# A change to a kernel

A Trainium2 kernel in Tile. Each change is traced through the code before it is run; then its result is given, and at the end why.

## The inputs

From the reference program:

~~~python
D_MODEL = 1024
BATCH = 1
SEQ = 512
DEPTH = 1
DEC_BATCH = 8
DEC_SEQ = 8
PAST_LEN = 4096
PAGE_SIZE = 128
HEAD_DIM = 64
D_RWKV = D_MODEL // 2
N_RWKV_HEADS = D_RWKV // HEAD_DIM
D_CONV = D_MODEL // 4
CONV_WIDTH = 31
D_XATTN = D_MODEL // 4
N_XATTN_HEADS = 4
XATTN_HEAD_DIM = D_XATTN // N_XATTN_HEADS
N_MEM = 256
LORA_DECAY = 64
LORA_A = 64
LORA_G = 160
D_SHIFT = 3 * D_RWKV + LORA_DECAY + LORA_A + LORA_G
N_BRANCH = 3
D_IN = D_SHIFT + 2 * D_CONV + D_XATTN + N_BRANCH * D_MODEL
D_FF = 2816
RMS_EPS = 1e-6
LN_EPS = 1e-5
GN_EPS = 64e-5
kernel_name = 'hybrid_rwkv7_conformer_conv_memxattn_macaron_step'
_first_inputs = setup_inputs
_narrow_inputs = setup_inputs
~~~

The reference program's inputs, by name, type and shape:

~~~text
x_prompt: float32 [1, 512, 1024]
mem_prompt: float32 [1, 256, 1024]
x_sample: float32 [8, 8, 1024]
state_wkv: float32 [1, 8, 8, 64, 64]
state_shift: float32 [1, 8, 1824]
state_conv: float32 [1, 8, 30, 256]
cache_mem_k: float32 [1, 8, 256, 4, 64]
cache_mem_v: float32 [1, 8, 256, 4, 64]
ffn1_norm: float32 [1, 1024]
ffn1_w_up: float32 [1, 1024, 5632]
ffn1_w_down: float32 [1, 2816, 1024]
mix_norm: float32 [1, 1024]
w_in: float32 [1, 1024, 5664]
mu_shift: float32 [1, 1824]
w0: float32 [1, 512]
w_decay_up: float32 [1, 64, 512]
a0: float32 [1, 512]
w_a_up: float32 [1, 64, 512]
w_g_up: float32 [1, 160, 512]
k_k: float32 [1, 512]
k_a: float32 [1, 512]
r_k: float32 [1, 8, 64]
gn_g: float32 [1, 512]
gn_b: float32 [1, 512]
w_rwkv_out: float32 [1, 512, 1024]
glu_b: float32 [1, 512]
conv_w: float32 [1, 31, 256]
conv_b: float32 [1, 256]
conv_ln_g: float32 [1, 256]
conv_ln_b: float32 [1, 256]
w_conv_out: float32 [1, 256, 1024]
w_mem_kv: float32 [1, 1024, 512]
w_xattn_out: float32 [1, 256, 1024]
w_o: float32 [1, 1024, 1024]
ffn2_norm: float32 [1, 1024]
ffn2_w_up: float32 [1, 1024, 5632]
ffn2_w_down: float32 [1, 2816, 1024]
final_norm: float32 [1024]
~~~

## The kernel

This version passes the check below. Parts that the changes do not touch are left out, as marked.

~~~python
from contextlib import ExitStack
import concourse.bass as bass
import concourse.tile as tile
from concourse import mybir
F32 = mybir.dt.float32
F32R = mybir.dt.float32r
AF = mybir.ActivationFunctionType
ALU = mybir.AluOpType
AX = mybir.AxisListType
PSUM = bass.MemoryType.PSUM
DRAM = bass.MemoryType.DRAM
D = 1024
SEQ = 512
NB = 8
TS = 8
N = SEQ + NB * TS
H = N // 2
FF = 2816
NF = FF // 128
FGROUPS = (6, 4, 4, 4, 4)
PLAIN = 5
NORMED = 1
ROOMS = (8, 9, 10, 11, 12, 0, 1, 2, 3, 4, 8, 9, 10, 11, 5, 6, 7, 0, 8, 9, 10, 11)
PLAN = ("A0 P0 I0 Y3 G0 P1 J0 I1 Y3 X1 J1 B0 X3 P2 I2 Y2 X2 P3 J2 X2 I3 C0 Z2 J3 B2 Z4 L0 Z2")
PADN = 8 * 65 + 8 * 9
GRP = 11
NPROB = 36
_COLS = {}
_NCOL = 0
# ... lines 30 to 34 left out
_CC = {"ident": 0, "ones": 128, "bd": 256, "cen": 384, "mp": 512, "ms": 640, "bm": 768, "eye": 776}
_NCC = 776 + GRP * 32
def _q8(t, q):
    return t.rearrange("p (b q) -> p b q", q=q)
class _Builder:
    def __init__(self, tc, a, dbg=None):
        self.tc, self.a, self.nc = tc, a, tc.nc
        self.V, self.A, self.T, self.G = tc.nc.vector, tc.nc.scalar, tc.nc.tensor, tc.nc.gpsimd
        self.dma = tc.nc.sync.dma_start
        self.store = tc.nc.sync.dma_start
        self.made, self.ya = {}, {}
        self.dbg = dbg or (lambda name, t: None)
    def par(self, name, i=0, rows=128):
        c = _COLS[name] + i
        return self.pv[:rows, c:c + 1]
    def con(self, name, w=128):
        return self.cst[:, _CC[name]:_CC[name] + w]
    def weight_pools(self, E=None, raw=0, split=0):
        self.wps, self.wqs, self.nw, self.nq = [self.wp] * 2, [self.wq] * 3, 0, 0
        if E:
            self.wps += [E(self.tc.tile_pool(name="we", bufs=raw, side="right"))] * raw
            self.wqs += [E(self.tc.tile_pool(name="wf", bufs=split, side="right"))] * split
    def wtile(self):
        self.nw += 1
        return self.wps[self.nw % len(self.wps)].tile([128, 1024], F32, name="w")
    def wparts(self):
        self.nq += 1
        return [self.wqs[self.nq % len(self.wqs)].tile([128, 512], F32R, name="w" + t) for t in "hl"]
    def wload(self, src, n, cap=512):
        w = self.wtile()[:, :n]
        self.dma(w if len(src.shape) == 2 else w.rearrange("p (j c) -> p j c", j=src.shape[1]), src)
        parts = []
        for c in range(0, n, cap):
            x = w[:, c:min(c + cap, n)]
            hl = [t[:, :x.shape[1]] for t in self.wparts()]
            self.split(hl[0], hl[1], x)
            parts.append(hl)
        return lambda i, a, b: parts[a // cap][i][:, a % cap:(b - 1) % cap + 1]
    def split(self, hi, lo, x):
        self.A.copy(hi, x)
        self.V.tensor_tensor(lo, x, hi.bitcast(F32), ALU.subtract)
    def bank(self, tag="p"):
        return self.ps[tag].tile([128, 512], F32, name=tag, tag=tag)
    def mm3(self, p, w, x, n, h, m=128):
        c = slice(h * H, (h + 1) * H)
        for k in range(n):
            self.mm3k(p, w(0, k * m, (k + 1) * m), w(1, k * m, (k + 1) * m), x[k], c, k, n)
    def mm3k(self, p, wh, wl, x, c, k, n):
        for i, (l, r) in enumerate(((wh, 0), (wh, 1), (wl, 0))):
            self.T.matmul(p, l, x[r][:, c], start=k == 0 and i == 0, stop=k == n - 1 and i == 2)
    def proj(self, src, x, n=8, m=128):
        w = self.wload(src, n * m, 512 // m * m)
        ps = []
        for h in range(2):
            p = self.bank()[:m, :H]
            self.mm3(p, w, x, n, h, m)
            ps.append((slice(h * H, (h + 1) * H), p))
        return ps
    def full(self, tag, *ops):
        for h in range(2):
            c = slice(h * H, (h + 1) * H)
            p = self.bank(tag)[:, :H]
            for i, (l, r) in enumerate(ops):
                self.T.matmul(p, l, r[:, c], start=i == 0, stop=i == len(ops) - 1)
            yield c, p
    def sums(self, tag, ops, sel, c):
        w = sel.shape[1]
        b = self.blocks(c)
        p = self.bank(tag)[:, :len(b) * w]
        for i, (o, _) in enumerate(b):
            for q, t in enumerate(ops):
                self.T.matmul(p[:, i * w:(i + 1) * w], t[:, o:o + 128], sel, start=q == 0, stop=q == len(ops) - 1)
        return p
    def spread(self, tag, r, c=slice(0, N)):
        b = self.blocks(c)
        for i0 in range(0, len(b), 4):
            d = slice(b[i0][0] + b[i0][1], b[i0:i0 + 4][-1][0] + 128)
            p = self.bank(tag)[:, :d.stop - d.start]
            for i, (o, f) in enumerate(b[i0:i0 + 4], i0):
                self.T.matmul(p[:, o + f - d.start:o + 128 - d.start], r[f:, i], self.con("ident")[f:, f:],
                              start=True, stop=True)
            yield d, p
    def heads(self, t, r):
        t = t.rearrange("p (b c) -> p b c", c=64)
        self.A.copy(t, r.unsqueeze(2).broadcast_to([128, 10, 64]))
        return t.rearrange("p (b h) c -> p b (h c)", h=2)
    @staticmethod
    def blocks(c):
        n = (c.stop - c.start) // 128
        b = [(c.start + 128 * i, 0) for i in range(n)]
        if (c.stop - c.start) % 128:
            b.append((c.stop - 128, c.start + 128 * (n + 1) - c.stop))
        return b
    def busy(self, l, r, n):
        p = self.bank()[:, :r.shape[1]]
        for _ in range(n):
            self.tc.keep_in_program_order(self.T.matmul(p, l, r, start=True, stop=True))
    def build(self):
        tc, a = self.tc, self.a
        with ExitStack() as st:
            E = st.enter_context
            cp = E(tc.tile_pool(name="cp", bufs=1))
            self.wp = E(tc.tile_pool(name="wp", bufs=2))
            self.wq = E(tc.tile_pool(name="wq", bufs=3))
            self.xp = E(tc.tile_pool(name="xp", bufs=1))
            dr = E(tc.tile_pool(name="dr", bufs=1, space=DRAM))
            self.dr2 = E(tc.tile_pool(name="dr2", bufs=2, space=DRAM))
            self.pv = cp.tile([128, _NCOL], F32, name="pv")
            self.cst = cp.tile([128, _NCC], F32, name="cst")
            self.eps = cp.tile([128, 2], F32, name="eps")
            self.omu = cp.tile([128, 15], F32, name="omu")
            self.oka = cp.tile([128, 4], F32, name="oka")
            self.d_x1 = [dr.tile([128, N], F32, name=f"d_x1{i}") for i in range(8)]
            self.d_mb = [dr.tile([128, N], F32, name=f"d_mb{i}") for i in range(8)]
            self.d_g0 = [dr.tile([128, N], F32, name=f"d_g0{i}") for i in range(8)]
            self.d_ya = [dr.tile([128, N], F32, name=f"d_ya{i}") for i in range(4)]
            self.d_w = [dr.tile([128, N], F32, name=f"d_w{i}") for i in range(4)]
            self.d_a = [dr.tile([128, N], F32, name=f"d_a{i}") for i in range(4)]
            self.d_gt = [dr.tile([128, N], F32, name=f"d_gt{i}") for i in range(4)]
            s_mem = ExitStack()
            mp = s_mem.enter_context(tc.tile_pool(name="mem", bufs=1))
            with ExitStack() as sf:
                F = sf.enter_context
                self.psum(F, p=8)
                x1p = F(tc.tile_pool(name="x1", bufs=1))
                fp = F(tc.tile_pool(name="f1", bufs=2))
                hp = F(tc.tile_pool(name="h1", bufs=1))
                self.strassen_pools(F)
                self.weight_pools(F, 2, 1)
                x = [x1p.tile([128, N], F32, name=f"x{k}") for k in range(8)]
                idle = fp.tile([128, H], F32, name="m1")[:, :128]
# ... lines 166 to 193 left out
            R = lambda name, bufs=1, st=sr: st.enter_context(tc.tile_pool(name=name, bufs=bufs, side="right"))
# ... lines 195 to 202 left out
            self.b1 = sb.enter_context(tc.tile_pool(name="b1", bufs=1))
            B = lambda name, bufs=1: sl.enter_context(tc.tile_pool(name=name, bufs=bufs))
# ... lines 205 to 209 left out
            for step in PLAN.split():
# ... lines 211 to 230 left out
                else:
                    self.conv(cv, us)
                    s_cv.close()
                    bp = sr.enter_context(tc.tile_pool(name="bp", bufs=1, side="right"))
# ... lines 235 to 241 left out
            x2p = E(tc.tile_pool(name="x2", bufs=1, side="right"))
            x = [x2p.tile([128, N], F32, name=f"x2{k}") for k in range(8)]
            fp = E(tc.tile_pool(name="f2", bufs=2, side="right"))
            with tc.tile_pool(name="mg", bufs=1) as mg, tc.tile_pool(name="mt", bufs=4) as mt:
                self.merge(x, mg, mt)
            sb.close()
            with tc.tile_pool(name="h2", bufs=1) as hp, ExitStack() as sf:
# ... lines 249 to 251 left out
    def padded(t):
        return _q8(t[:, :520], 65), _q8(t[:, 520:592], 9)
    def psum(self, E, **bufs):
        self.ps = {t: E(self.tc.tile_pool(name="ps" + t, bufs=n, space=PSUM)) for t, n in bufs.items()}
    def strassen_pools(self, F):
        self.xe = F(self.tc.tile_pool(name="xe", bufs=1))
        self.sp = F(self.tc.tile_pool(name="sp", bufs=4))
    def xg(self):
        return [[self.xp.tile([128, N], F32R, name=f"x{2 * k + i}") for i in range(2)] for k in range(8)]
    def rstd(self, fp, ss, c):
        q = self.sums("p", [ss], self.con("ones", 1), c)
        t = fp.tile([128, 5], F32, name="rt", bufs=2)[:, :q.shape[1]]
        self.V.tensor_scalar(t, q, 1.0 / D, 1e-6, ALU.mult, ALU.add)
        self.A.activation(t, t, AF.Sqrt)
        self.V.reciprocal(t, t)
        return t
    def rows(self, t, c, r=None):
        for d, p in self.spread("p", t.unsqueeze(2).broadcast_to([128, t.shape[1], 128]), c):
            if r is None:
                return p
            self.A.copy(r[:, d.start - c.start:d.stop - c.start], p)
        return r
    def sumsq(self, fp, ss, x, k, s):
        if k == 0:
            self.A.activation(ss[:, s], x[:, s], AF.Square)
        else:
            sq = fp.tile([128, N], F32, name="t1")
            self.A.activation(sq[:, s], x[:, s], AF.Square)
            self.V.tensor_tensor(ss[:, s], ss[:, s], sq[:, s], ALU.add)
    def operands(self, x, g, r, p):
        V = self.V
        t = self.sp.tile([128, 4, H], F32, name="n", bufs=NORMED)
# ... lines 284 to 286 left out
        two = lambda: self.sp.tile([128, N], F32, name="p").rearrange("p (i c) -> p i c", c=H)
        t13, t24 = two(), two()
        ops = {}
        def part(names, src):
            o = self.xe.tile([128, len(names), 2, H], F32R, name=names[0] + str(p))
            self.split(o[:, :, 0], o[:, :, 1], src)
            ops.update((n, o[:, i]) for i, n in enumerate(names))
# ... lines 294 to 301 left out
    def raws(self, wu, f):
        w = [self.wtile() for _ in range(2)]
        for m in range(2):
            self.dma(w[m], wu[2 * f + m])
        return w
    def strassen(self, fp, w, xs):
        V, A = self.V, self.A
        a11, a12, a21, a22 = (t.rearrange("p (k e c) -> p k e c", e=2, c=128)[:, :, e, :] for t in w for e in range(2))
        def total(u, v):
            s = self.sp.tile([128, N], F32, name="p")[:, :512].rearrange("p (k c) -> p k c", c=128)
            V.tensor_tensor(s, u, v, ALU.add)
            return s
        def product(p, src, b, first):
            hl = self.wparts()
            v = [t.rearrange("p (k c) -> p k c", c=128) for t in hl]
            self.split(v[0], v[1], src)
            for k in range(4):
                c = slice(128 * k, 128 * k + 128)
                for q, (l, o) in enumerate(((0, 0), (0, 1), (1, 0))):
                    self.T.matmul(p, hl[l][:, c], xs[k][b][:, o], start=first and k == 0 and q == 0,
                                  stop=k == 3 and q == 2, skip_group_check=True)
        pa, pb, pc = (self.bank()[:, :H] for _ in range(3))
        m1 = fp.tile([128, H], F32, name="m1")
        t1, t2 = (fp.tile([128, N], F32, name=n) for n in ("t1", "t2"))
# ... lines 326 to 343 left out
    def ffn(self, x, hp, fp, g, wu, wd, done, raw=None, mid=None, kv=()):
        V, A = self.V, self.A
        room = lambda s: [(self.xp if s < 8 else hp).tile([128, N], F32R, name=f"x{2 * s + i}") for i in range(2)]
        xg = self.xg()
        rn = fp.tile([128, N], F32, name="rn", bufs=1)
        c = slice(0, N)
        r = [rn[:, h * H:(h + 1) * H] for h in range(2)]
        for k in range(8):
# ... lines 352 to 355 left out
            if raw:
                if k == 0:
                    pre = [[(slice(h * H, (h + 1) * H), self.bank()[:, :H]) for h in range(2)] for _ in range(3)]
                hl = self.xe.tile([128, 2, 2, H], F32R, name=("t1", "b11")[k // 4] + str(k % 4))
# ... lines 360 to 379 left out
        def plain(f):
            t1, t2 = (fp.tile([128, N], F32, name=n) for n in ("t1", "t2"))
            for i, t in enumerate((t1, t2)):
                for (c, q), ri in zip(up(2 * f + i), r):
                    V.tensor_tensor(t[:, c], q, ri, ALU.mult)
                if i == 0:
                    A.activation(t1, t1, AF.Silu)
            return hidden(f, t1, t2)
        def down(m, h, f0):
            for c, p in self.proj(wd[m, :, f0 * 128:(f0 + len(h)) * 128], h, len(h)):
                V.scalar_tensor_tensor(x[m][:, c], p, 0.5, x[m][:, c], ALU.mult, ALU.add)
        def hidden(f, t1, t2):
            hj = room(ROOMS[f])
            V.tensor_tensor(t2, t2, t1, ALU.mult)
            self.split(hj[0], hj[1], t2)
            return hj
        first, xs = [], []
# ... lines 397 to 419 left out
        for m in range(8):
            o = self.xe.tile([128, 2, 2, H], F32R, name=("t1", "b11")[m // 4] + str(m % 4))
# ... lines 422 to 425 left out
        ss = self.sp.tile([128, N], F32, name="p")
# ... lines 427 to 453 left out
    def mem_load(self, mp):
        self.m = [self.xe.tile([128, 2, H], F32R, name=f"b22{k}")[:, :, :256] for k in range(4)]
        self.m += [self.xe.tile([128, 2, 2, H], F32R, name=f"t2{k}")[:, 0, :, :256] for k in range(4)]
        for j in range(2):
            w = self.wtile().rearrange("p (k t) -> p k t", k=4)
            self.dma(w, self.a["mem"][:, 4 * j:4 * j + 4, :])
            for k in range(4):
                t = self.m[4 * j + k]
                self.split(t[:, 0], t[:, 1], w[:, k])
        self.kv0 = mp.tile([128, 4, 256], F32, name="kv0")
    def mem_k(self):
        m = self.m
        for c in range(2):
            w = self.wload(self.a["wk"][c], 1024)
            p = self.bank()[:, :256]
            for k in range(8):
                self.mm3k(p, w(0, k * 128, (k + 1) * 128), w(1, k * 128, (k + 1) * 128), [m[k][:, 0], m[k][:, 1]],
                          slice(0, 256), k, 8)
            self.A.copy(self.kv0[:, c, :], p)
        self.dma(self.a["memk"], self.kv0[:, :2, :])
# ... lines 474 to 487 left out
    def mem_keep(self, kv):
        self.kT = kv.tile([128, 2, 2, 256], F32, name="kT")
        self.vm = kv.tile([128, 2, 256], F32, name="vm")
        self.G.memset(self.kT, 0.0)
        for h in range(2):
            o = slice(64 * h, 64 * h + 64)
            self.A.copy(self.kT[o, :, h, :], self.kv0[o, :2, :])
        self.A.copy(self.vm, self.kv0[:, 2:, :])
    def mix_norm(self, x, fp, s, r):
        if s.start == 0:
            self.xn = self.xg()
        for k in range(8):
            self.dma(self.d_x1[k][:, s], x[k][:, s])
            t = fp.tile([128, N], F32, name="t2")[:, :H]
            self.V.scalar_tensor_tensor(t, x[k][:, s], self.par("gm", k), r, ALU.mult, ALU.mult)
            self.split(self.xn[k][0][:, s], self.xn[k][1][:, s], t)
    def shifted(self, m, out, zp):
        V, A = self.V, self.A
        rows = 96 if m == 14 else 128
        p = self.proj(self.a["w14"] if m == 14 else self.a["win"][m], self.xn, 8, rows)
        self.z.reverse()
        z = self.z[0][:rows]
# ... lines 510 to 515 left out
        t = zp.tile([128, SEQ + 9 * NB], F32, name="zt")[:rows]
        A.activation(t, z[:, :SEQ + 9 * NB], AF.Copy, scale=self.par("mu", m, rows))
        om = self.omu[:rows, m:m + 1]
        V.scalar_tensor_tensor(out[:, :SEQ], z[:, 1:1 + SEQ], om, t[:, :SEQ], ALU.mult, ALU.add)
        V.scalar_tensor_tensor(_q8(out[:, SEQ:], 8), zs[:, :, 1:9], om, _q8(t[:, SEQ:], 9)[:, :, 1:9], ALU.mult, ALU.add)
    def lora(self, lp):
        a = self.a
        self.ssh = lp.tile([128, 15, NB], F32, name="ssh")
        self.sho = lp.tile([128, 15, 9], F32, name="sho")
        self.G.memset(self.sho[:, 14, :], 0.0)
        self.dma(self.ssh, a["ssh"])
        aux = lp.tile([128, 600], F32, name="aux")
        self.t11 = aux[64:96, :N].rearrange("p (h c t) -> p h c t", h=2, c=9)
        self.zz = aux[96:128, :16 * 33].rearrange("p (h c t) -> p h c t", h=2, c=8)
        self.z = [lp.tile([128, SEQ + 81], F32, name=f"z{i}") for i in range(2)]
        self.gi = lp.tile([128, PADN], F32, name="gi")
        self.st = [lp.tile([128, 128], F32, name=f"st{i}") for i in range(6)]
        self.ms = lp.tile([128, NB, 128], F32, name="ms")
        self.ax = lp.tile([128, 9, 64], F32, name="ax")
# ... lines 535 to 539 left out
        for t in self.st + [self.ms, self.ax]:
            self.G.memset(t, 0.0)
        with self.tc.tile_pool(name="lz", bufs=1) as zp:
            self.low_rank(zp)
    def low_rank(self, zp):
        V, A, T, a, b1 = self.V, self.A, self.T, self.a, self.b1
        two = lambda name, n: zp.tile([128, 2, n], F32R, name=name)
        sub = lambda o, x, hi: V.tensor_tensor(o, x, hi.bitcast(F32), ALU.subtract)
        wh, wl, gh, gl = two("wh", 512), zp.tile([128, 512], F32R, name="wl"), two("gh", 512), zp.tile(
            [128, 512], F32R, name="gl")
        xs, lg, gs = two("xs", N), two("lg", N), zp.tile([128, N], F32R, name="gs")
        x = b1.tile([128, N], F32, name="k")
        self.shifted(12, x, b1)
        A.activation(x[:64], x[:64], AF.Tanh)
        for i in range(2):
            o, q = slice(64 * i, 64 * i + 64), slice(64 - 64 * i, 128 - 64 * i)
            A.copy(xs[o, i], x[o])
            sub(xs[q, i], x[o], xs[o, i])
        x = b1.tile([128, N], F32, name="r")
        self.shifted(13, x, b1)
        A.activation(x, x, AF.Sigmoid)
        self.split(lg[:, 0], lg[:, 1], x)
        x = b1.tile([128, N], F32, name="av")[:96]
        self.shifted(14, x, b1)
        A.activation(x, x, AF.Sigmoid)
        A.copy(gs[:96], x)
        sub(gs[32:64], x[32:64], gs[32:64])
        t = b1.tile([128, 1024], F32, name="lt")
        self.dma(t, a["wda"])
        t = t.rearrange("p (i c) -> p i c", i=2)
        A.copy(wh, t)
        for i in range(2):
            o = slice(64 * i, 64 * i + 64)
            sub(wl[o], t[o, i], wh[o, i])
        t = [b1.tile([128, PADN], F32, name=n)[:, :512] for n in ("w", "g")]
        for i in range(2):
            self.dma(t[i], a["wg"][:, 512 * i:512 * i + 512])
            A.copy(gh[:, i], t[i])
        sub(gl, t[0], gh[:, 0])
        sub(gh[64:96, 1], t[1][64:96], gh[64:96, 1])
        def products(*ops):
            for h in range(2):
                c = slice(h * H, (h + 1) * H)
                p = self.bank("g")[:, :H]
                for q, (l, r) in enumerate(ops):
                    T.matmul(p, l, r[:, c], start=q == 0, stop=q == len(ops) - 1)
                yield c, p
        for j in range(4):
            ch = slice(128 * j, 128 * j + 128)
            for i, (par, out, name) in enumerate((("w0", self.d_w, "bv"), ("a0", self.d_a, ("k", "r")[j % 2]))):
                t = b1.tile([128, N], F32, name=name, bufs=2 - i)
                o = slice(64 * i, 64 * i + 64)
                for c, p in products((wh[:, i, ch], xs[:, i]), (wl[o, ch], xs[o, i])):
                    A.activation(t[:, c], p, AF.Sigmoid, bias=self.par(par, j))
                self.store(out[j], t)
            t = b1.tile([128, N], F32, name=("av", "zt")[j % 2])
            for c, p in products((gh[:, 0, ch], lg[:, 0]), (gh[:, 0, ch], lg[:, 1]), (gl[:, ch], lg[:, 0]),
                                 (gh[:96, 1, ch], gs[:96])):
                A.copy(t[:, c], p)
            self.store(self.d_gt[j], t)
    def glu(self, ap, cc):
        V, A, a = self.V, self.A, self.a
        us = []
        self.cs = [cc.tile([128, N], F32, name=f"cc{j}") for j in range(2)]
        for j in range(2):
            up = ap.tile([128, 30 + SEQ], F32, name=f"up{j}")
            ue = ap.tile([128, NB, 38], F32, name=f"ue{j}")
# ... lines 607 to 609 left out
            sg = ap.tile([128, N], F32, name="sg", bufs=2)
# ... lines 611 to 622 left out
    def conv(self, ap, us):
        V, A, a = self.V, self.A, self.a
# ... lines 625 to 635 left out
        mean = ap.tile([128, N], F32, name="sg", bufs=2)
# ... lines 637 to 639 left out
        for j in range(2):
            V.tensor_tensor(cs[j], cs[j], mean, ALU.subtract)
            sq.append(ap.tile([128, N], F32, name="sg", bufs=2))
            A.activation(sq[j], cs[j], AF.Square)
        p = self.sums("g", sq, self.con("ones", 1), slice(0, N))
        r = ap.tile([128, 5], F32, name="rt")
        A.activation(r, p, AF.Sqrt, scale=1.0 / 256, bias=self.eps[:, 1:2])
# ... lines 647 to 653 left out
    def conv_out(self, bp):
        self.cb = [[bp.tile([128, N], F32R, name=f"cb{j}{i}") for i in "hl"] for j in range(2)]
        for (hi, lo), c in zip(self.cb, self.cs):
            self.split(hi, lo, c)
    def softmax(self, ap, p, s):
        V, A = self.V, self.A
        n = p.shape[1]
        mx = ap.tile([128, 2], F32, name="mx", bufs=2)[:, :n]
        sm = ap.tile([128, 2], F32, name="sm", bufs=2)[:, :n]
        V.tensor_reduce(mx, p, op=ALU.max, axis=AX.X)
        V.tensor_scalar(mx, mx, -0.125, None, ALU.mult)
        for i in range(n):
            A.activation(s[:, i, :], p[:, i, :], AF.Exp, bias=mx[:, i:i + 1], scale=0.125, accum_out=sm[:, i:i + 1])
        V.reciprocal(sm, sm)
        return sm
    def attention(self, ap, op):
        V, A, T, a = self.V, self.A, self.T, self.a
        ident = self.con("ident")
        q = []
        for j in range(2):
            q.append(ap.tile([128, N], F32, name=f"q{j}"))
            for c, p in self.proj(a["win"][18 + j], self.xn):
                A.copy(q[j][:, c], p)
        self.oc = [[op.tile([128, N], F32R, name=f"oc{j}{i}") for i in "hl"] for j in range(2)]
        for j in range(2):
            for t in range(4):
                ps = self.bank("c").rearrange("p (h m) -> p h m", h=2)
                T.matmul(ps, q[j][:, t * 128:(t + 1) * 128], self.kT[:, j], start=True, stop=True)
                s = ap.tile([128, 2, 256], F32, name="s", bufs=2)
# ... lines 683 to 688 left out
                pt = ap.tile([128, 2, 2, 128], F32, name="pt", bufs=2)
                A.copy(pt, ps.rearrange("p (h m t) -> p h m t", h=2, m=2))
                ps = self.bank("c")[:, :256]
                ot = ap.tile([128, 128], F32, name="ot", bufs=2)
# ... lines 693 to 703 left out
        qs = ap.tile([128, 2, NB, 32], F32, name="qs")
# ... lines 705 to 711 left out
        for g in range(2):
            ps = self.bank("c")[:, :256]
            for b in range(4):
                kc = ap.tile([128, 2, 256], F32, name="kc", bufs=3)
# ... lines 716 to 718 left out
            s = ap.tile([128, 2, 256], F32, name="s", bufs=2)
# ... lines 720 to 724 left out
            pts = ap.tile([128, 256], F32, name="pts")
            A.copy(pts, ps[:, :256])
            for b in range(4):
                vc = ap.tile([128, 2, 256], F32, name="vc", bufs=3)
# ... lines 729 to 742 left out
    def gate(self, pool, n, i):
        g = pool.tile([128, N], F32, name="gate", bufs=2)
        for c, p in self.proj(self.a["win"][20 + 8 * n + i], self.xn):
            self.A.activation(g[:, c], p, AF.Sigmoid)
        return g
    def gated(self, pool, n, wname, y, i, first):
        g = self.gate(pool, n, i)
        for c, p in self.proj(self.a["w" + wname][i], y, 2):
            self.V.tensor_tensor(g[:, c], p, g[:, c], ALU.mult)
        if not first:
            m = pool.tile([128, N], F32, name="gm", bufs=1)
            self.dma(m, self.d_mb[i])
            self.V.tensor_tensor(g, g, m, ALU.add)
        self.store(self.d_mb[i], g)
    def prep(self, j):
        V, A, T, a = self.V, self.A, self.T, self.a
        b1, b2 = self.b1, self.b2[j % 2]
        con, par = self.con, self.par
        ident, bd = con("ident"), con("bd")
        tmp = lambda name, bufs=1: b1.tile([128, N], F32, name=name, bufs=bufs)
        def parts(t, o=0):
            return _q8(t[:, :SEQ], 64), _q8(t[:, SEQ:N], 8)
        k, r, v = tmp("k"), tmp("r"), tmp("v")
        sg = b1.tile([128, 640], F32, name="u1", bufs=2)[:, :N]
        self.dma(sg, self.d_w[j])
        w = b1.tile([128, PADN], F32, name="w")
        g = b1.tile([128, PADN], F32, name="g")
# ... lines 770 to 775 left out
        gc = b2.tile([128, 16], F32, name="gc")
# ... lines 777 to 780 left out
        ra = b2.tile([128, 9, 2, 64], F32, name="ra")
        kb = b1.tile([128, 9, 2, 64], F32, name="kb")
# ... lines 783 to 786 left out
        before = self.padded(g)[0][:, :, 0:64], self.padded(g)[1][:, :, 0:8]
        after = self.padded(g)[0][:, :, 1:65], self.padded(g)[1][:, :, 1:9]
        rafter = self.padded(rg)[0][:, :, 1:65], self.padded(rg)[1][:, :, 1:9]
        self.shifted(4 + j, k, b1)
        sq = b1.tile([128, 640], F32, name="u1", bufs=2)[:, :N]
        A.activation(sq, k, AF.Square, scale=par("kk", j))
        p = self.sums("g", [sq], bd[:, ::64], slice(0, N))
        rt = b1.tile([128, 10], F32, name="rt")
        A.activation(rt, p, AF.Sqrt)
        V.tensor_scalar(rt, rt, 1e-12, None, ALU.max)
        V.reciprocal(rt, rt)
        nr = b1.tile([128, 640], F32, name="u1", bufs=2)[:, :N]
        for c, p in self.spread("g", self.heads(b1.tile([128, 640], F32, name="u1", bufs=2), rt)):
            V.scalar_tensor_tensor(nr[:, c], k[:, c], par("kk", j), p, ALU.mult, ALU.mult)
        for o, x, y in zip(ra_a, parts(nr), before):
            V.scalar_tensor_tensor(o, x, -1.0, y, ALU.mult, ALU.mult)
        V.tensor_tensor(nr, nr, av, ALU.mult)
        for o, x, y in zip(kb_b, parts(nr), rafter):
            V.tensor_tensor(o, x, y, ALU.mult)
        A.activation(av, av, AF.Identity, scale=par("ka", j), bias=self.oka[:, j:j + 1])
        V.tensor_tensor(k, k, av, ALU.mult)
        for o, x, y in zip(kb_k, parts(k), rafter):
            V.tensor_tensor(o, x, y, ALU.mult)
        self.shifted(j, r, b1)
        for o, x, y in zip(ra_r, parts(r), after):
            V.tensor_tensor(o, x, y, ALU.mult)
        V.scalar_tensor_tensor(k, r, par("rk", j), k, ALU.mult, ALU.mult)
        self.shifted(8 + j, v, b1)
        bv = tmp("bv", 2)
        for c, p in self.full("g", (bd, k)):
            V.tensor_tensor(bv[:, c], p, v[:, c], ALU.mult)
        self.dbg(f"v{j}", v)
        self.dbg(f"bv{j}", bv)
        gr = b2.tile([128, 2, 9, 128], F32, name="gr")
        for c in range(0, 9, 4):
            n = min(4, 9 - c)
            m = con("mp" if c < 8 else "ms").unsqueeze(1).broadcast_to([128, n, 128])
            for h in range(2):
                o = slice(64 * h, 64 * h + 64)
                ps = self.bank("g")
                for i in range(n):
                    T.matmul(ps[:, i * 128:(i + 1) * 128], kb[o, c + i].rearrange("p a t -> p (a t)"),
                             ra[o, c + i].rearrange("p a t -> p (a t)"), start=True, stop=True)
                V.tensor_tensor(gr[:, h, c:c + n, :], ps[:, :n * 128].rearrange("p (i t) -> p i t", t=128), m, ALU.mult)
        kbt = b2.tile([128, 9, 128], F32, name="kbt")
        vu = b2.tile([128, 9, 128], F32, name="vu")
        for c in range(0, 9, 4):
            n = min(4, 9 - c)
            ps = self.bank("g")
            for i in range(n):
                T.transpose(ps[:, i * 128:(i + 1) * 128], kb[:, c + i].rearrange("p a t -> p (a t)"), ident)
            A.copy(kbt[:, c:c + n, :], ps[:, :n * 128].rearrange("p (i t) -> p i t", t=128))
            ps = self.bank("g")
            for i in range(n):
                T.transpose(ps[:64, i * 128:(i + 1) * 128], v[:, (c + i) * 64:(c + i + 1) * 64], ident)
            A.copy(vu[:64, c:c + n, :], ps[:64, :n * 128].rearrange("p (i t) -> p i t", t=128))
        self.made[j] = gr, kbt, vu, ra, gc, bv
    def chains(self, j):
        both = [self.chunks(i) for i in (j, j + 1)]
        samples = [s for i in (j, j + 1) for s in self.sample_chunk(i)]
        for step in range(24):
            for c in both:
                next(c)
            if step % 3 == 2 and samples:
                samples.pop(0)()
        for c in both:
            next(c, None)
        for i in (j, j + 1):
            self.mixed(i)
    def mixed(self, j):
        V, A, T = self.V, self.A, self.T
        con, par, b3 = self.con, self.par, self.b3
        gr, kbt, vu, ra, gc, bv = self.made[j]
        tag = "cg"[j % 2]
        sq, rs = (b3.tile([128, 640], F32, name="u2", bufs=3)[:, :N] for _ in range(2))
        for c0, c1 in ((0, 5), (5, 9)):
            c = slice(64 * c0, 64 * c1)
            p = self.bank(tag)[:, :64 * (c1 - c0)]
            T.matmul(_q8(p, 64), con("cen"), ra[:, c0:c1, 0, :], start=True, stop=True)
            A.copy(rs[:, c], p)
            A.activation(sq[:, c], rs[:, c], AF.Square)
        p = self.sums(tag, [sq], con("bd")[:, ::64], slice(0, N))
        rt = b3.tile([128, 10], F32, name="rt")
        A.activation(rt, p, AF.Sqrt, scale=1.0 / 64, bias=self.eps[:, 0:1])
        V.reciprocal(rt, rt)
        for c, p in self.spread(tag, self.heads(b3.tile([128, 640], F32, name="u2", bufs=3), rt)):
            V.tensor_tensor(rs[:, c], rs[:, c], p, ALU.mult)
        A.activation(rs, rs, AF.Identity, scale=par("gng", j), bias=par("gnb", j))
        V.tensor_tensor(rs, rs, bv, ALU.add)
        gt = b3.tile([128, N], F32, name="gt")
        self.dma(gt, self.d_gt[j])
        V.tensor_tensor(rs, gt, rs, ALU.mult)
        self.dbg(f"ya{j}", rs)
        if j < 2:
            self.store(self.d_ya[j], rs)
        else:
            self.ya[j] = self.room_ya(j)
            self.split(*self.ya[j], rs)
    def room_ya(self, j):
        return [self.b1.tile([128, 640], F32R, name=n, bufs=2)[:, :N] if n == "u1" else self.b1.tile([128, N], F32R, name=n)
                for n in (("k", "r"), ("av", "zt"), ("w", "g"), ("u1", "u1"))[j]]
    def load_ya(self):
        for j in range(2):
            t = self.wtile()[:, :N]
            self.dma(t, self.d_ya[j])
            self.ya[j] = self.room_ya(j)
            self.split(*self.ya[j], t)
    def inverse(self, j):
        V, A = self.V, self.A
        b1, gr = self.b1, self.made[j][0]
        s1 = self.dr2.tile([NPROB, 1024], F32, name="s1")
        s2 = self.dr2.tile([NPROB, 33 * 32], F32, name="s2")
        s3 = self.dr2.tile([18, 32, 33], F32, name="s3")
        np_ = 3 * NPROB
        lt = b1.tile([128, 1024], F32, name="lt")[:np_]
        tt = b1.tile([128, GRP, 32], F32, name="tt")[:np_]
        t2 = b1.tile([128, 368], F32, name="pr")[:np_, :32 * GRP].rearrange("p (t j) -> p t j", j=GRP)
# ... lines 904 to 910 left out
        sub = b1.tile([128, 11], F32, name="sub")[:np_]
# ... lines 912 to 915 left out
        for t in [*range(1, 22, 2), *range(23, 32)]:
            m = 2 if t < 22 else 1
            n, e = (t + m - 1) // 3 + 1, t + m
            pr = b1.tile([128, 368], F32, name="pr")[:np_, :n * m * e].rearrange("p (n m e) -> p n m e", n=n, m=m)
            V.tensor_tensor(pr, tt[:, :n, :e].unsqueeze(2).broadcast_to([np_, n, m, e]),
                            l3[:, t:e, :e].unsqueeze(1).broadcast_to([np_, n, m, e]), ALU.mult)
            V.tensor_reduce(tt[:, :n, t:e], pr, op=ALU.add, axis=AX.X)
            if m == 2:
                V.scalar_tensor_tensor(tt[:, :n, t + 1], tt[:, :n, t], sub[:, t // 2:t // 2 + 1], tt[:, :n, t + 1],
                                       ALU.mult, ALU.add)
        A.copy(t2, tt.rearrange("p j t -> p t j"))
        for g in range(3):
# ... lines 928 to 933 left out
    def joined(self, j):
        A, T, gr = self.A, self.T, self.made[j][0]
        t1, zz = self.t11, self.zz
        ps = self.bank("c").rearrange("p (h c t) -> p h c t", h=2, t=32)
        for h in range(2):
            for c in range(8):
                T.matmul(ps[96:128, h, c, :], gr[64:96, h, c, 96:128], t1[:, h, c, :], start=True, stop=True)
        for g in range(3):
            n = min(GRP, 32 - GRP * g)
            A.copy(zz.rearrange("p h c (j g) -> p h c g j", g=3)[:, :, :, g, :n],
                   ps[96:128, :, :, GRP * g:GRP * g + n])
        ps = self.bank("c").rearrange("p (h c t) -> p h c t", h=2, t=32)
        for h in range(2):
            for c in range(8):
                T.matmul(ps[64:96, h, c, :], zz[:, h, c, :32], gr[96:128, h, c, 96:128], start=True, stop=True)
        A.copy(gr[64:96, :, :8, 96:128], ps[64:96])
    def sides(self, j, c, ps, inter):
        T = self.T
        gr, kbt, vu, ra, gc, bv = self.made[j]
        for h in range(2):
            T.matmul(ps[64:, 64 * h:64 * h + 64], gr[:64, h, c, 64:], vu[:64, c, 64 * h:64 * h + 64],
                     start=h == 0 or not inter, stop=not inter)
        for i, (l, r) in enumerate(inter):
            T.matmul(ps[64:, :128], l, r, start=False, stop=i == len(inter) - 1)
        xs = self.b3.tile([128, 128], F32, name="xs", bufs=2)
        self.A.copy(xs[64:], ps[64:, :128])
        return xs
    def solve(self, j, c, ps, xs):
        gr, kbt, vu, ra, gc, bv = self.made[j]
        for h in range(2):
            self.T.matmul(ps[64:, 128 + 64 * h:192 + 64 * h], gr[64:, h, c, 64:], xs[64:, 64 * h:64 * h + 64],
                          start=True, stop=True)
        self.A.copy(vu[64:, c, :], ps[64:, 128:256])
    def outputs(self, j, c, ps, states):
        gr, kbt, vu, ra, gc, bv = self.made[j]
        for h in range(2):
            s = slice(64 * h, 64 * h + 64)
            self.T.matmul(ps[s, 384:448], vu[:, c, s], gr[:, h, c, :64], start=True, stop=not states)
        for i, (t, m) in enumerate(states):
            self.T.matmul(ps[:, 384 + t.start:384 + t.stop], m, ra[:, c, 0, t], start=False, stop=i == len(states) - 1)
        self.A.copy(ra[:, c, 0, :], ps[:, 384:448])
    def chunks(self, j):
        V, A, T = self.V, self.A, self.T
        gr, kbt, vu, ra, gc, bv = self.made[j]
        st = self.st[3 * (j % 2):3 * (j % 2) + 3]
        m = None
        for c in range(8):
            ps = self.bank("cg"[j % 2])
            xs = self.sides(j, c, ps, [(ra[:, c, 1, :], m)] if c else [])
            yield
            self.solve(j, c, ps, xs)
            yield
            T.matmul(ps[:, 256:384], kbt[:, c, :], vu[:, c, :], start=True, stop=True)
            mn = st[c % 3]
            if c:
                mg = self.b3.tile([128, 128], F32, name=f"mg{j % 2}")
                A.activation(mg, m, AF.Copy, scale=gc[:, c:c + 1])
            for h in range(2):
                s = slice(64 * h, 64 * h + 64)
                if c:
                    V.scalar_tensor_tensor(mn[s, s], ps[s, 256 + 64 * h:320 + 64 * h], gc[s, c:c + 1], mg[s, s],
                                           ALU.mult, ALU.add)
                else:
                    V.tensor_scalar(mn[s, s], ps[s, 256 + 64 * h:320 + 64 * h], gc[s, c:c + 1], None, ALU.mult)
            self.outputs(j, c, ps, [(slice(0, 64), m)] if c else [])
            m = mn
            yield
        for h in range(2):
            s = slice(64 * h, 64 * h + 64)
            self.store(self.a["wso"][j, s], m[s, s])
    def sample_chunk(self, j):
        V, A, T = self.V, self.A, self.T
        gr, kbt, vu, ra, gc, bv = self.made[j]
        b3, ms, ax = self.b3, self.ms, self.ax
        halves = [slice(0, 64), slice(64, 128)]
        def first():
            for s in halves:
                self.dma(ms[s, :, s], self.a["wst"][j, s])
            A.copy(_q8(ax.rearrange("p b t -> p (b t)"), 72)[:, :, :8], _q8(ra[:, 8, 1, :], 8))
            first.ps = self.bank("c")
            first.xs = self.sides(j, 8, first.ps, [(ax[:, b, :], ms[:, b, :]) for b in range(NB)])
        def second():
            self.solve(j, 8, first.ps, first.xs)
            self.outputs(j, 8, first.ps, [(slice(8 * b, 8 * b + 8), ms[:, b, :]) for b in range(NB)])
        def third():
            ps = self.bank("c").rearrange("p (b v) -> p b v", v=64)
            for s in halves:
                vx = b3.tile([128, 640], F32, name="u2", bufs=3)[:, :NB * 64].rearrange("p (b v) -> p b v", v=64)
                V.tensor_tensor(vx, vu[:, 8:9, s].broadcast_to([128, NB, 64]),
                                self.con("bm", NB).unsqueeze(2).broadcast_to([128, NB, 64]), ALU.mult)
                T.matmul(ps[s], kbt[:, 8, s], vx, start=True, stop=True)
            for s in halves:
                V.tensor_tensor(ms[s, :, s], ms[s, :, s], ps[s], ALU.add)
                V.tensor_tensor(ms[s, :, s], ms[s, :, s], gc[s, 8:16].unsqueeze(2).broadcast_to([64, NB, 64]), ALU.mult)
                self.store(self.a["wss"][j, s], ms[s, :, s])
        return first, second, third
    def merge(self, x, mg, mt):
        V, A, a = self.V, self.A, self.a
        ya = [self.ya[j] for j in range(4)]
        mh = []
        for i in range(8):
            g = mt.tile([128, N], F32, name="gate")
            self.dma(g, self.d_g0[i])
            mb = mt.tile([128, N], F32, name="mb")
            self.dma(mb, self.d_mb[i])
            mh.append([mg.tile([128, N], F32R, name=f"m{q}{i}") for q in "hl"])
            if i % 2 == 0:
                w = self.wload(a["wya"][i:i + 2].rearrange("j p c -> p j c"), 1024)
            for h in range(2):
                c = slice(h * H, (h + 1) * H)
                p = self.bank()[:, :H]
                o = i % 2 * 512
                self.mm3(p, lambda q, f, t: w(q, o + f, o + t), ya, 4, h)
                V.tensor_tensor(g[:, c], p, g[:, c], ALU.mult)
                V.tensor_tensor(g[:, c], mb[:, c], g[:, c], ALU.add)
                if i == 7:
                    self.split(mh[i][0][:, c], mh[i][1][:, c], g[:, c])
            if i < 7:
                self.split(mh[i][0], mh[i][1], g)
        for m in range(8):
            x1 = mt.tile([128, N], F32, name="x1")
# ... lines 1055 to 1058 left out
    def final(self, x, fp, s, r, ks=range(8)):
        for k in ks:
            self.V.scalar_tensor_tensor(x[k][:, s], x[k][:, s], self.par("gf", k), r, ALU.mult, ALU.mult)
            (self.nc.scalar.dma_start if s.start and k % 2 else self.dma)(self.a["y"][:, k, s], x[k][:, s])
def _prep(inp):
# ... lines 1064 to 1069 left out
    def chan(t):
        n, c = t.shape
        return np.ascontiguousarray(t.T.reshape(c // 128, 128, n).transpose(1, 0, 2))
    def wt(w, cols=128):
        K, M = w.shape
        return np.ascontiguousarray(
            w.reshape(K // 128, 128, M // cols, cols).transpose(2, 1, 0, 3).reshape(M // cols, 128, K // 128 * cols))
    def vec(v):
        n = v.shape[0]
        if n % 128:
            v = np.concatenate([v, np.zeros(128 - n % 128, v.dtype)])
        return v.reshape(-1, 128).T
# ... lines 1082 to 1116 left out
    same = (i[:, None] // 64 == i[None, :] // 64).astype(np.float32)
# ... lines 1118 to 1133 left out
_OUTS = {
# ... lines 1135 to 1137 left out
def _unpack(o):
    import numpy as np
    y = o["y"].transpose(2, 1, 0).reshape(N, D)
    sh = o["sho"].transpose(2, 1, 0).reshape(9, 15 * 128)[:, :1824]
    cv = o["cvo"].transpose(2, 3, 1, 0).reshape(9, 30, 256)
    ws = o["wso"].reshape(1, 1, 8, 64, 64).transpose(0, 1, 2, 4, 3)
    wss = o["wss"].reshape(8, 64, NB, 64).transpose(2, 0, 3, 1)[None]
    mk = o["memk"].transpose(2, 1, 0).reshape(1, 1, 256, 4, 64)
    mv = o["memv"].transpose(1, 0, 2).reshape(1, 1, 256, 4, 64)
    out = (y[None, :SEQ], y[SEQ:].reshape(NB, TS, D), ws, sh[None, 0:1], cv[None, 0:1], mk, mv, wss, sh[None, 1:],
           cv[None, 1:])
    return tuple(np.ascontiguousarray(t) for t in out)
def kernel(**inputs):
# ... lines 1151 to 1156 left out
    for n, v in arrays.items():
        a[n] = nc.dram_tensor(n, v.shape, mybir.dt.from_np(v.dtype), kind="ExternalInput").ap()
    for n, s in _OUTS.items():
        a[n] = nc.dram_tensor(n, s, F32, kind="ExternalOutput").ap()
# ... lines 1161 to 1165 left out
~~~

## The check

Each version is built for the chip and then run in the instruction-level simulator with its race detector on. The run must end, and the outputs must be finite and agree with the reference within bounds. A version can fail by a data race, a semaphore race, a deadlock, NaN or inf, wrong values, a read of memory that it has not written, or a refusal by the build. The simulator fills memory that was never written with NaN and refuses most reads of bytes that still belong to an earlier tile. Tile gives a tile its slot at its first write; tiles of one tag take their slots in the order in which the code first writes them, while other ready work may be reordered; a deadlock over slots is found when the kernel is built. The race detector takes semaphore waits and drains, with what follows from them, as order. Queue order serves between TensorE's matmuls and transposes, except in the row-tile case below; on another engine it does not order a compute instruction's write after an earlier compute instruction's read, whatever the distance. It also counts as data races, when nothing orders them, two engines on one PSUM bank and 32-partition quadrant, reads included; two matmuls from different row tiles of one tiling mode into one bank and quadrant; and two Pool instructions in which different Q7 cores both read or both write the same 16 partitions, the cores being counted from each operand's start partition. A wait on an engine's compute instruction covers its earlier compute instructions. Most reads of SBUF or PSUM bytes last written under another tensor's name are refused, padding included.

## Change 1, to the kernel above

~~~diff
--- before.py
+++ after.py
@@ -529,7 +529,7 @@
         self.zz = aux[96:128, :16 * 33].rearrange("p (h c t) -> p h c t", h=2, c=8)
         self.z = [lp.tile([128, SEQ + 81], F32, name=f"z{i}") for i in range(2)]
         self.gi = lp.tile([128, PADN], F32, name="gi")
-        self.st = [lp.tile([128, 128], F32, name=f"st{i}") for i in range(6)]
+        self.st = [lp.tile([128, 2, 64], F32, name=f"st{i}") for i in range(3)]
         self.ms = lp.tile([128, NB, 128], F32, name="ms")
         self.ax = lp.tile([128, 9, 64], F32, name="ax")
         for t in self.z:
@@ -537,7 +537,7 @@
         self.G.memset(self.gi, 0.0)
         for t in self.padded(self.gi):
             self.G.memset(t[:, :, 0:1], 1.0)
-        for t in self.st + [self.ms, self.ax]:
+        for t in [self.ms, self.ax]:
             self.G.memset(t, 0.0)
         with self.tc.tile_pool(name="lz", bufs=1) as zp:
             self.low_rank(zp)
@@ -829,7 +829,9 @@
                              ra[o, c + i].rearrange("p a t -> p (a t)"), start=True, stop=True)
                 V.tensor_tensor(gr[:, h, c:c + n, :], ps[:, :n * 128].rearrange("p (i t) -> p i t", t=128), m, ALU.mult)
         kbt = b2.tile([128, 9, 128], F32, name="kbt")
-        vu = b2.tile([128, 9, 128], F32, name="vu")
+        if j % 2 == 0:
+            self.vu = self.b3.tile([128, 9, 2, 128], F32, name="vu")
+        vu = self.vu[:, :, j % 2, :]
         for c in range(0, 9, 4):
             n = min(4, 9 - c)
             ps = self.bank("g")
@@ -842,15 +844,8 @@
             A.copy(vu[:64, c:c + n, :], ps[:64, :n * 128].rearrange("p (i t) -> p i t", t=128))
         self.made[j] = gr, kbt, vu, ra, gc, bv
     def chains(self, j):
-        both = [self.chunks(i) for i in (j, j + 1)]
         samples = [s for i in (j, j + 1) for s in self.sample_chunk(i)]
-        for step in range(24):
-            for c in both:
-                next(c)
-            if step % 3 == 2 and samples:
-                samples.pop(0)()
-        for c in both:
-            next(c, None)
+        self.chunks(j, lambda: samples and samples.pop(0)())
         for i in (j, j + 1):
             self.mixed(i)
     def mixed(self, j):
@@ -955,7 +950,7 @@
                      start=h == 0 or not inter, stop=not inter)
         for i, (l, r) in enumerate(inter):
             T.matmul(ps[64:, :128], l, r, start=False, stop=i == len(inter) - 1)
-        xs = self.b3.tile([128, 128], F32, name="xs", bufs=2)
+        xs = self.b3.tile([128, 128], F32, name="xt")
         self.A.copy(xs[64:], ps[64:, :128])
         return xs
     def solve(self, j, c, ps, xs):
@@ -972,35 +967,52 @@
         for i, (t, m) in enumerate(states):
             self.T.matmul(ps[:, 384 + t.start:384 + t.stop], m, ra[:, c, 0, t], start=False, stop=i == len(states) - 1)
         self.A.copy(ra[:, c, 0, :], ps[:, 384:448])
-    def chunks(self, j):
+    def chunks(self, j, beside):
         V, A, T = self.V, self.A, self.T
-        gr, kbt, vu, ra, gc, bv = self.made[j]
-        st = self.st[3 * (j % 2):3 * (j % 2) + 3]
+        made = [self.made[j + i] for i in range(2)]
+        vb = self.vu
+        parts = [(i, h, slice(64 * h, 64 * h + 64)) for i in range(2) for h in range(2)]
+        col = lambda o, i, h: slice(o + 128 * i + 64 * h, o + 128 * i + 64 * h + 64)
         m = None
         for c in range(8):
-            ps = self.bank("cg"[j % 2])
-            xs = self.sides(j, c, ps, [(ra[:, c, 1, :], m)] if c else [])
-            yield
-            self.solve(j, c, ps, xs)
-            yield
-            T.matmul(ps[:, 256:384], kbt[:, c, :], vu[:, c, :], start=True, stop=True)
-            mn = st[c % 3]
-            if c:
-                mg = self.b3.tile([128, 128], F32, name=f"mg{j % 2}")
-                A.activation(mg, m, AF.Copy, scale=gc[:, c:c + 1])
-            for h in range(2):
-                s = slice(64 * h, 64 * h + 64)
+            ps = self.bank("c")
+            for i, h, s in parts:
+                gr, kbt, vu, ra, gc, bv = made[i]
+                T.matmul(ps[64:, col(0, i, h)], gr[:64, h, c, 64:], vu[:64, c, s], start=i == h == 0, stop=not c,
+                         skip_group_check=True)
+            for i, h, s in parts if c else []:
+                T.matmul(ps[64:, col(0, i, h)], made[i][3][s, c, 1, :], m[s, i, :], start=False, stop=True,
+                         skip_group_check=True)
+            xs = self.b3.tile([128, 256], F32, name="xs")
+            A.copy(xs[64:], ps[64:, :256])
+            for i, h, s in parts:
+                T.matmul(ps[64:, col(0, i, h)], made[i][0][64:, h, c, 64:], xs[64:, col(0, i, h)], start=True, stop=True)
+            A.copy(vb[64:, c].rearrange("p i v -> p (i v)"), ps[64:, :256])
+            for i, h, s in parts:
+                gr, kbt, vu, ra, gc, bv = made[i]
+                T.matmul(ps[s, 256 + 64 * i:320 + 64 * i], kbt[:, c, s], vu[:, c, s], start=True, stop=True)
+            mn = self.st[c % 3]
+            for i in range(2):
+                g = made[i][4][:, c:c + 1]
+                p = ps[:, 256 + 64 * i:320 + 64 * i]
                 if c:
-                    V.scalar_tensor_tensor(mn[s, s], ps[s, 256 + 64 * h:320 + 64 * h], gc[s, c:c + 1], mg[s, s],
-                                           ALU.mult, ALU.add)
+                    mg = self.b3.tile([128, 64], F32, name="mg", bufs=2)
+                    A.activation(mg, m[:, i], AF.Copy, scale=g)
+                    V.scalar_tensor_tensor(mn[:, i], p, g, mg, ALU.mult, ALU.add)
                 else:
-                    V.tensor_scalar(mn[s, s], ps[s, 256 + 64 * h:320 + 64 * h], gc[s, c:c + 1], None, ALU.mult)
-            self.outputs(j, c, ps, [(slice(0, 64), m)] if c else [])
+                    V.tensor_scalar(mn[:, i], p, g, None, ALU.mult)
+            for i, h, s in parts:
+                gr, kbt, vu, ra, gc, bv = made[i]
+                p = ps[s, 384 + 64 * i:448 + 64 * i]
+                T.matmul(p, vu[:, c, s], gr[:, h, c, :64], start=True, stop=not c, skip_group_check=True)
+                if c:
+                    T.matmul(p, m[s, i, :], ra[s, c, 0, :], start=False, stop=True, skip_group_check=True)
+            for i in range(2):
+                A.copy(made[i][3][:, c, 0, :], ps[:, 384 + 64 * i:448 + 64 * i])
             m = mn
-            yield
-        for h in range(2):
-            s = slice(64 * h, 64 * h + 64)
-            self.store(self.a["wso"][j, s], m[s, s])
+            beside()
+        for i in range(2):
+            self.store(self.a["wso"][j + i], m[:, i, :])
     def sample_chunk(self, j):
         V, A, T = self.V, self.A, self.T
         gr, kbt, vu, ra, gc, bv = self.made[j]
~~~

### Trace

1. The hunks, in order.
- `lora`: `st` goes from six [128,128] tiles to three [128,2,64] tiles.
- `lora`: the memset of `st` is removed; `ms` and `ax` keep theirs.
- `prep`: `vu` leaves `b2`; one [128,9,2,128] tile in `b3` is made at even `j`, each `j` uses `[:, :, j % 2, :]`.
- `chains`: one call of `chunks(j, beside)`; one sample step runs after each chunk.
- `sides`: tag `xs` (bufs 2) becomes `xt`, now used by the sample path only.
- `chunks`: both `j` share one bank of tag "c" per chunk; new matmul operands, columns and flags; `xs` [128,256]; `mg` [128,64] bufs 2; stores of `m[:, i, :]` to `wso`.

2. `st` without memset. Is any byte read unwritten? At c=0 `V.tensor_scalar(mn[:, i], p, g, ...)` writes all 128 partitions by 64 columns for i=0,1, which is all of `st[0]`. Its source `ps[:, 256+64i:320+64i]` is written by `ps[s, 256 + 64 * i:320 + 64 * i]` for both h. `m` is `None` at c=0 and read only under `if c`. Slots run c=0→st0, 1→st1, 2→st2, 3→st0, 7→st1; `mn` and `m` always differ. Every read follows a full write.

3. `self.vu`. PLAN gives the order P0, P1, B0, P2, P3, B2; the dispatch lines in `build` are left out, so the letters are read as `prep` and `chains`. `vb = self.vu` at B0 is the tile of P0, since P2 comes later; at B2 it is the tile of P2. The second tile is first written after all readers of the first are traced, so one slot forms no cycle. Partitions 0:64 are written in `prep` for chunks 0–8, per half. Partitions 64:128 are written by `A.copy(vb[64:, c]...)` for c=0–7 before `vu[:, c, s]` is read, and by `solve` for chunk 8. `(i v)` merges strides 128 and 1 into 256 contiguous elements, matching `ps[64:, :256]`.

4. Space. `b3` gains 9·2·128·4 = 9216 bytes per partition; each `b2` loses 4608; `lp` loses 3072−1536 = 1536. `xs`+`xt` take 1024+512 against 2·512 before, `mg` takes 2·256 against 2·512, a net of zero. The pool openings are left out, so no total can be formed; the printed tiles shrink overall.

5. Slots of tag "c" and `xt`. `first()` runs after chunk 0 and holds `first.ps` until `second()` after chunk 1, whose `ps` is a second "c" tile; `third()` follows chunk 2. In traced order two "c" tiles are live together. The old order had two as well: the even chain took a "c" bank at step 3, between `first` (step 2) and `second` (step 5). The count of "c" banks is left out, but the demand does not rise. `xt` is written after chunks 0 and 3, read after chunks 1 and 4, so one slot alternates cleanly. After chunks 6 and 7 `samples` is empty and `beside()` does nothing.

6. Bank columns. `col(0,i,h)` gives 0:64, 64:128, 128:192, 192:256; states use 256:320 and 320:384; outputs use 384:448 and 448:512. All lie in 512 fp32 columns, one bank.

7. Written-bits. The Trainium skill, "PSUM — Partial Sum Buffer", states that a starting matmul clears bits, not data, over the bank in the quadrants it writes, and that a matmul without the flag overwrites where the bit is clear. Only i=h=0 starts in the first loop, clearing quadrants 2 and 3; the other three overwrite disjoint columns; the second loop adds onto set bits. Solve and state matmuls are single start/stop writes. In the output loop the start on `p` is followed directly by its own accumulation, and the next start in those quadrants comes after. The sums come out as intended; the state columns keep their data for the VectorE read.

8. Row tiles at c=0. First loop: `gr[:64, h, c, 64:]` and `vu[:64, c, s]`, K=64 from partition 0, M=64, output `ps[64:, ...]`: row tile 0, quadrants 2 and 3. Solve: `made[i][0][64:, h, c, 64:]` and `xs[64:, ...]`, K=64 from partition 64: row tile 64, same bank and quadrants. Are they ordered? `A.copy(xs[64:], ps[64:, :256])` waits on all four first matmuls, and each solve matmul waits on that copy for `xs`. That chain of waits orders them. State and output matmuls have K=128, another tiling mode. Chunk 0 holds no unordered pair.

9. Row tiles at c=1. The first loop again writes `ps[64:, 0:256]` from row tile 0. The second loop now runs:
`T.matmul(ps[64:, col(0, i, h)], made[i][3][s, c, 1, :], m[s, i, :], start=False, ...)`.
- i=0,h=0: operands on partitions 0:64, K=64, M=64, row tile 0, columns 0:64.
- i=0,h=1: operands on partitions 64:128, K=64, M=64, row tile 64, columns 64:128.
- i=1: the same pair into 128:192 and 192:256.
All write quadrants 2 and 3 of one bank in the same 64×64 mode. Is there a wait between i=0,h=0 and i=0,h=1? The second one needs `ra[64:128, 1, 1, :]` from `prep` and `st0[64:128, 0]` from VectorE in chunk 0. Neither producer follows any matmul of chunk 1: the VectorE write depends on chunk 0's bank only. No ScalarE or VectorE access to the chunk 1 bank is traced before `A.copy(xs[64:], ...)`, which needs all eight matmuls. Tile gives two TensorE instructions queue order only, and the check does not accept queue order across row tiles. The same skill page warns that two TensorE writes from different row tiles of one tiling mode into one bank and quadrant collide, disjoint columns or not. The old line used `ra[:, c, 1, :]` against the block-diagonal `m` with K=128, outside this mode. `skip_group_check=True` concerns the accumulation group and adds no wait. Whatever order the scheduler picks among the eight, row tile 0 and row tile 64 writes meet with no other engine between them. This is a data race, and it repeats for c=2 to 7 and at B2.

10. Output accumulation at c≥1. `m[s, i, :]` with `ra[s, c, 0, :]` into `ps[s, ...]`: row tile 0 goes to quadrants 0–1, row tile 64 to quadrants 2–3, so these two share no quadrant. Against the earlier row tile 0 writes in quadrants 2–3, the output matmuls follow the wait on the `vb` copy, which follows those writes. No second race arises here.

11. Other engines. VectorE reads columns 256:384 while TensorE writes 384:512 and ScalarE copies from them, all in one tile; Tile serializes same-bank pairs of different engines. `scalar_tensor_tensor(mn[:, i], p, g, mg, ...)` has one PSUM input, and `g` and `mg` both start at partition 0. `A.copy(made[i][3][:, c, 0, :], ...)` reads the result of the matmuls that read those `ra` bytes, so it is ordered after them.

12. Stores. `_unpack` reshapes `wso` to 8·64·64 elements and the old store indexed `[j, s]` with [64,64], so `wso[j + i]` is [128,64], the shape of `m[:, i, :]`, with `m` = `st1` after c=7.

13. Weighing. No printed line forces a build refusal: shapes match, output partitions start at 0 or 64, and slot demand is no higher than before. A build refusal for space, or a stop by the accumulation-group check on the unflagged solve and state matmuls, stays possible but is not shown by printed lines. Steps 2, 3 and 7 leave no unwritten read or wrong sum. The pair in step 9 is unordered on every schedule and is met at chunk 1 of `chains(0)`. The forecast is a data race between row tiles 0 and 64 on one PSUM bank.

Verdict before the run: it fails with a data race (chance of passing: 6 in 100).

### Result

The version failed with a data race.

~~~text
PsumBankConflict: PSUM bank conflict (core 0): PE WRITE(c_7909) and the earlier PE WRITE(c_7909) both use PSUM bank 7, partitions 64-95, and nothing orders them: the earlier instruction is PE instruction #4934 and engine PE is only synchronized with PE instructions through #4929. PSUM collision: two Tensor Engine matmuls from different row tiles (stationary operands at SBUF partitions 0 and 64, tiling mode 64x64) write the same PSUM bank quadrant (partitions 64-127 and 64-127) without ordering. The PE array runs different row tiles of one tiling mode concurrently; on trn2 this is NRT error 1004 (PSUM_COLLISION) at 4 or more fp32 columns per matmul and silently wrong sums at 1-2 columns.
Prior Instruction I-7914 :  PE Matmult wait:S[DVE_49]>=1052 out=[dt.float32@c_7909_set+32768:[[512, 64], [1, 64]]] in=[dt.float32@st0_5314_set:[[128, 64], [1, 64]], dt.float32@ra_6216_set+192:[[1152, 64], [1, 64]]] start_tensor_calc=False stop_tensor_calc=True tile_size=(64, 64) tile_position=(0, 64) 
Current Instruction I-7915 :  PE Matmult out=[dt.float32@c_7909_set+32832:[[512, 64], [1, 64]]] in=[dt.float32@st0_5314_set+8192:[[128, 64], [1, 64]], dt.float32@ra_6216_set+73920:[[1152, 64], [1, 64]]] start_tensor_calc=False stop_tensor_calc=True tile_size=(64, 64) tile_position=(64, 64) 
~~~

## Trying a fix

Step 9 found this: I-7914 is its i=0, h=0 matmul (row tile 0, c_7909 column 0), I-7915 its h=1 partner (row tile 64, column 64), in quadrants 2 and 3. A repair needs another engine's wait on that bank between the two row tiles.

~~~diff
--- before.py
+++ after.py
@@ -979,11 +979,14 @@
             for i, h, s in parts:
                 gr, kbt, vu, ra, gc, bv = made[i]
-                T.matmul(ps[64:, col(0, i, h)], gr[:64, h, c, 64:], vu[:64, c, s], start=i == h == 0, stop=not c,
-                         skip_group_check=True)
-            for i, h, s in parts if c else []:
-                T.matmul(ps[64:, col(0, i, h)], made[i][3][s, c, 1, :], m[s, i, :], start=False, stop=True,
+                T.matmul(ps[64:, col(0, i, h)], gr[:64, h, c, 64:], vu[:64, c, s], start=i == h == 0, stop=True,
                          skip_group_check=True)
             xs = self.b3.tile([128, 256], F32, name="xs")
-            A.copy(xs[64:], ps[64:, :256])
+            xv, pv = (t[64:, :256].rearrange("p (i h v) -> p i h v", i=2, h=2) for t in (xs, ps))
+            for h in range(2):
+                s = slice(64 * h, 64 * h + 64)
+                for i in range(2) if c else []:
+                    T.matmul(ps[64:, col(0, i, h)], made[i][3][s, c, 1, :], m[s, i, :], start=False, stop=True,
+                             skip_group_check=True)
+                A.copy(xv[:, :, h], pv[:, :, h])
             for i, h, s in parts:
                 T.matmul(ps[64:, col(0, i, h)], made[i][0][64:, h, c, 64:], xs[64:, col(0, i, h)], start=True, stop=True)
~~~

The h=0 copy follows every row tile 0 write; Tile serializes the same bank between engines, so both h=1 matmuls wait for it. The h=1 copy precedes the solve, whose start clears the bits. No tile or bank is added. Risks are the accumulation after the h=0 copy, the strided copies and a fault hidden after chunk 1; all look moderate. Chance of passing: 82 in 100.

The patched version passed the check.

The run confirms that the split copies order the two row tiles, and that the sums and slots hold; it was not run on a chip. The patch cures the fault. It gives up the single copy into `xs`, also at c=0, where no unordered pair exists, and the h=1 state products now wait for ScalarE. "A repair needs another engine's wait" is too strong: K=128 or separate banks avoid the pair. The `stop=True` hunk is not proven alone.

## Why change 1 failed

The rule comes from the message and from the Trainium skill, "PSUM — Partial Sum Buffer", which agree: different row tiles of one tiling mode must not write one bank and quadrant unordered. At 64 columns a chip would report error 1004 when the two overlap (not run). Before the change, K=128 against the block-diagonal `m` kept the state product out of the 64x64 mode.

The trace in hindsight. Step 9 decided it. Step 3 guessed the meaning of the PLAN letters, step 5 lacked the count of "c" banks, step 4 lacked the pool openings, and step 12 inferred the shape of `wso`; all rested on left-out lines. The failing run already settled the doubts of step 13: the build accepted the space and the slots, and the unflagged solve and state matmuls of chunk 0 ran without a refusal. The message fixes chunk 1 but not the chain; `chains(0)` is likely. The failing version stopped before c=2 to 7, so the repeats there were not seen. The patched version keeps the operands and columns of step 7 and passed, so its sums and the stores of step 12 hold there. No second fault showed.

To carry over. When a K=128 matmul against a block-diagonal operand is split into two K=64 matmuls with operands starting at partitions 0 and 64, check whether the two, or one of them and another matmul from a different row tile, write the same PSUM bank and quadrant in one tiling mode. If they do, a semaphore wait or drain, such as a wait on another engine's copy of the first result, must lie between them, since disjoint columns and TensorE queue order do not separate row tiles.
